# Per-batch software pipeline for the index-deduplication steps, with explicit program order on the tensor and vector engines and a reshaped slot permutation

A Trainium2 kernel in Tile, reviewed for correctness before it was run.

## The reference

~~~python
import numpy as np
def setup_inputs():
    batch, seq, dim = 32, 512, 1024
    return {
        "x": np.random.randn(batch, seq, dim).astype(np.float32),
        "indices": np.random.randint(0, seq, (batch, 128)).astype(np.int32),
    }
def reference(x: np.ndarray, indices: np.ndarray) -> np.ndarray:
    batch = x.shape[0]
    result = np.zeros((batch, indices.shape[1], x.shape[2]), dtype=np.float32)
    for b in range(batch):
        result[b] = x[b, indices[b]]
    return result.astype(np.float32)
import numpy as _np_drawn
_drawn = setup_inputs
def setup_inputs():
    _np_drawn.random.seed(57895437)
    return _drawn()
~~~

## The kernel before

This version passed the check below.

~~~python
from contextlib import ExitStack
import concourse.bass as bass
import concourse.tile as tile
from concourse import mybir
from concourse._compat import with_exitstack
F32 = mybir.dt.float32
F16 = mybir.dt.float16
I32 = mybir.dt.int32
ALU = mybir.AluOpType
@with_exitstack
def kernel_body(ctx, tc, x, indices, out):
    nc = tc.nc
    B, S, D = x.shape
    N = indices.shape[1]
    HEAD, RING, FAR, AHEAD = 3, 8, 1024, 8
    assert S <= FAR
    const = ctx.enter_context(tc.tile_pool(name="const", bufs=1))
    ring = ctx.enter_context(tc.tile_pool(name="ring", bufs=1))
    rows = ctx.enter_context(tc.tile_pool(name="rows", bufs=1))
    pick = ctx.enter_context(tc.tile_pool(name="pick", bufs=1))
    junkp = ctx.enter_context(tc.tile_pool(name="junk", bufs=4))
    PS = bass.MemoryType.PSUM
    pbc = ctx.enter_context(tc.tile_pool(name="pbc", bufs=2, space=PS))
    psm = ctx.enter_context(tc.tile_pool(name="psm", bufs=2, space=PS))
    pout = ctx.enter_context(tc.tile_pool(name="pout", bufs=2, space=PS))
    first = const.tile([N, 1], indices.dtype, name="first")
    nc.sync.dma_start(out=first[:], in_=indices.rearrange("b n -> n b")[:, 0:1])
    v = const.tile([B, N], indices.dtype, name="v")
    nc.sync.dma_start(out=v[:], in_=indices)
    def low(t):
        return t[:].bitcast(I32).rearrange("p (n two) -> p n two", two=2)[:, :, 0]
    diff = const.tile([N, N], I32, name="diff")
    nc.gpsimd.iota(diff[:], pattern=[[1, N]], base=0, channel_multiplier=-1)
    rank = const.tile([N, 16, 8], I32, name="rank")
    for e in range(16):
        fold = 0
        for bit, col in enumerate((7, 5, 6, 3)):
            fold ^= col * (e >> bit & 1)
        steps = [[(-16 if fold >> bit & 1 else 16) << bit, 2] for bit in (2, 1, 0)]
        nc.gpsimd.iota(rank[:, e], pattern=steps, base=e + 16 * fold, channel_multiplier=0)
    shift = const.tile([N, 2, 16], I32, name="shift")
    nc.gpsimd.iota(shift[:], pattern=[[0, 2], [1, 16]], base=0, channel_multiplier=0)
    zero = const.tile([N, 1], F32, name="zero")
    nc.vector.memset(zero[:], 0.0)
    ident = const.tile([B, B], F16, name="ident")
    nc.vector.tensor_scalar(out=ident[:], in0=diff[:B, :B], scalar1=0, scalar2=None, op0=ALU.is_equal)
    below = const.tile([N, N], F16, name="below")
    nc.vector.tensor_scalar(out=below[:], in0=diff[:], scalar1=0, scalar2=None, op0=ALU.is_lt)
    above = const.tile([N, N], F16, name="above")
    turn = const.tile([N, N], F16, name="turn")
    nc.vector.tensor_copy(out=turn[:], in_=rank[:].rearrange("p e q -> p (e q)"))
    masks = nc.vector.tensor_scalar(out=above[:], in0=diff[:], scalar1=0, scalar2=None, op0=ALU.is_gt)
    vf = const.tile([B, N], F16, name="vf")
    with tc.issue_after(masks.ins):
        nc.vector.tensor_copy(out=vf[:], in_=low(v))
    tr = psm.tile([N, B], F32, name="sm")
    nc.tensor.matmul(tr[:], lhsT=vf[:], rhs=ident[:], start=True, stop=True)
    idxT = const.tile([N, B], I32, name="idxT")
    nc.vector.tensor_copy(out=idxT[:], in_=tr[:])
    idxF = const.tile([N, B], F32, name="idxF")
    nc.vector.tensor_copy(out=idxF[:], in_=tr[:])
    near = const.tile([N, B], F16, name="near")
    nc.vector.tensor_scalar(out=near[:], in0=tr[:], scalar1=float(-FAR), scalar2=None, op0=ALU.add)
    xf = x.flatten_outer_dims()
    of = out.flatten_outer_dims()
    def gather(dst, at, b, **kw):
        nc.gpsimd.indirect_dma_start(
            out=dst[:], out_offset=None,
            in_=xf[:], in_offset=bass.IndirectOffsetOnAxis(ap=at, axis=0),
            element_offset=b * S * D, **kw)
    blocks = [rows.tile([N, D], F32, name=f"block{b}") for b in range(B)]
    for b in range(HEAD):
        gather(blocks[b], first[:].bitcast(I32)[:, 0:1] if b == 0 else idxT[:, b:b + 1], b)
        nc.sync.dma_start(out=of[b * N:(b + 1) * N], in_=blocks[b][:])
    cnt = const.tile([N, B], F32, name="cnt")
    lead = const.tile([N, B], F32, name="lead")
    lead16 = const.tile([N, B], F16, name="lead16")
    nth = const.tile([N, B], I32, name="nth")
    slot = const.tile([N, B], F32, name="slot")
    atF = const.tile([N, B], F32, name="atF")
    at = const.tile([N, B], I32, name="at")
    spread = {}
    def prep(g0, g1):
        n, w = g1 - g0, slice(g0, g1)
        bc = pbc.tile([N, 4, N], F32, name="bc")
        for b in range(g0, g1):
            nc.tensor.matmul(bc[:, b - g0], lhsT=ident[:, b:b + 1].to_broadcast([B, N]),
                             rhs=vf[:], start=True, stop=True)
        for b in range(g0, g1):
            junk = junkp.tile([N, N], F16, name="junk")
            nc.vector.scalar_tensor_tensor(
                out=junk[:], in0=bc[:, b - g0], scalar=idxF[:, b:b + 1],
                in1=below[:], op0=ALU.is_equal, op1=ALU.mult, accum_out=cnt[:, b:b + 1])
        nc.vector.tensor_scalar(out=lead16[:, w], in0=cnt[:, w], scalar1=0.0, scalar2=None, op0=ALU.is_equal)
        nc.vector.tensor_scalar(out=lead[:, w], in0=cnt[:, w], scalar1=0.0, scalar2=None, op0=ALU.is_equal)
        sm = psm.tile([N, B], F32, name="sm")
        nc.tensor.matmul(sm[:, :n], lhsT=above[:], rhs=lead16[:, w], start=True, stop=True)
        nc.vector.tensor_copy(out=nth[:, w], in_=sm[:, :n])
        nc.vector.tensor_tensor(out=nth[:, w], in0=nth[:, w],
                                in1=shift[:].rearrange("p t s -> p (t s)")[:, w], op=ALU.bitwise_xor)
        nc.vector.tensor_copy(out=slot[:, w], in_=nth[:, w])
        for b in range(g0, g1):
            pack = junkp.tile([N, N], F16, name="pack")
            nc.vector.tensor_scalar(out=pack[:], in0=turn[:], scalar1=slot[:, b:b + 1],
                                    scalar2=lead[:, b:b + 1], op0=ALU.is_equal, op1=ALU.mult)
            last = nc.tensor.matmul(sm[:, 4 + b - g0:5 + b - g0], lhsT=pack[:], rhs=near[:, b:b + 1],
                                    start=True, stop=True)
        nc.vector.tensor_scalar(out=at[:, w], in0=sm[:, 4:4 + n], scalar1=float(FAR), scalar2=None, op0=ALU.add)
        nc.vector.tensor_scalar(out=atF[:, w], in0=sm[:, 4:4 + n], scalar1=float(FAR), scalar2=None, op0=ALU.add)
        for b in range(g0, g1):
            s = pick.tile([N, N], F32, name=f"s{b}")
            nc.vector.tensor_scalar(out=s[:], in0=bc[:, b - g0], scalar1=atF[:, b:b + 1],
                                    scalar2=None, op0=ALU.is_equal)
            spread[b] = s
        return last
    held = []
    for k in range(RING):
        u = ring.tile([N, D], F32, name=f"u{k}")
        nc.scalar.copy(out=u[:], in_=zero[:].to_broadcast([N, D]))
        held.append(u)
    groups = [(HEAD, HEAD + 2)] + [(g, min(g + 4, B)) for g in range(HEAD + 2, B, 4)]
    done = 0
    for b in range(HEAD, B):
        while done < len(groups) and groups[done][0] <= b + AHEAD:
            last = prep(*groups[done])
            done += 1
        u = held[(b - HEAD) % RING]
        gather(u, at[:, b:b + 1], b, bounds_check=S - 1, oob_is_err=False)
        ps = pout.tile([N, D], F32, name="ps")
        with tc.issue_after(last.ins):
            for h in range(2):
                nc.tensor.matmul(ps[:, h * 512:(h + 1) * 512], lhsT=spread[b][:],
                                 rhs=u[:, h * 512:(h + 1) * 512], start=True, stop=True)
        if b < HEAD + 10:
            nc.scalar.copy(out=blocks[b][:], in_=ps[:])
        else:
            nc.vector.tensor_copy(out=blocks[b][:, :512], in_=ps[:, :512])
            nc.scalar.copy(out=blocks[b][:, 512:], in_=ps[:, 512:])
        nc.sync.dma_start(out=of[b * N:(b + 1) * N], in_=blocks[b][:])
_INS = ['x', 'indices']
_OUTS = [((32, 128, 1024), 'float32')]
def kernel(**inputs):
    import numpy as _np
    import concourse.bacc as _bacc
    import concourse.tile as _tile
    from concourse import mybir as _mybir
    from concourse.bass_utils import run_bass_kernel_spmd as _run
    nc = _bacc.Bacc("TRN2", target_bir_lowering=False, num_devices=1)
    arrays, args = {}, []
    for name in _INS:
        a = _np.ascontiguousarray(inputs[name])
        if a.dtype.kind in "iu":
            a = a.astype(_np.int64)
        arrays[f"in_{name}_dram"] = a
        args.append(nc.dram_tensor(f"in_{name}_dram", a.shape, _mybir.dt.from_np(a.dtype), kind="ExternalInput").ap())
    for i, (shape, dtype) in enumerate(_OUTS):
        dt = _mybir.dt.from_np(_np.dtype(dtype))
        args.append(nc.dram_tensor(f"out_{i}_dram", shape, dt, kind="ExternalOutput").ap())
    with _tile.TileContext(nc) as tc:
        kernel_body(tc, *args)
    r = _run(nc, [arrays], core_ids=[0])
    got = tuple(r.results[0][f"out_{i}_dram"] for i in range(len(_OUTS)))
    return got[0]
~~~

## The change

The kernel gathers each distinct row of a batch once into a ring buffer, then spreads the rows to their output positions with a one-hot matmul. This version replaces the grouped `prep` with three per-batch stages, `step0`, `step1` and `step2`, staggered over trips. A small `InOrder` helper keeps TensorE and VectorE in written order, so the short preparation matmuls interleave with the large spreading ones. All `ps` evacuation moves to ScalarE, and the slot permutation is built with eight iotas instead of sixteen.

~~~diff
--- before.py
+++ after.py
@@ -6,14 +6,24 @@
 F32 = mybir.dt.float32
 F16 = mybir.dt.float16
 I32 = mybir.dt.int32
 ALU = mybir.AluOpType
+class InOrder:
+    def __init__(self, tc):
+        self.tc, self.last = tc, None
+    def __call__(self, do, *args, **kw):
+        if self.last is None:
+            self.last = do(*args, **kw)
+        else:
+            with self.tc.issue_after(self.last.ins):
+                self.last = do(*args, **kw)
+        return self.last
 @with_exitstack
 def kernel_body(ctx, tc, x, indices, out):
     nc = tc.nc
     B, S, D = x.shape
     N = indices.shape[1]
-    HEAD, RING, FAR, AHEAD = 3, 8, 1024, 8
+    HEAD, RING, FAR, AHEAD = 3, 8, 1024, 9
     assert S <= FAR
     const = ctx.enter_context(tc.tile_pool(name="const", bufs=1))
     ring = ctx.enter_context(tc.tile_pool(name="ring", bufs=1))
     rows = ctx.enter_context(tc.tile_pool(name="rows", bufs=1))
@@ -22,122 +32,134 @@
     PS = bass.MemoryType.PSUM
     pbc = ctx.enter_context(tc.tile_pool(name="pbc", bufs=2, space=PS))
     psm = ctx.enter_context(tc.tile_pool(name="psm", bufs=2, space=PS))
     pout = ctx.enter_context(tc.tile_pool(name="pout", bufs=2, space=PS))
+    pe, dve = InOrder(tc), InOrder(tc)
+    mm, v = nc.tensor.matmul, nc.vector
     first = const.tile([N, 1], indices.dtype, name="first")
     nc.sync.dma_start(out=first[:], in_=indices.rearrange("b n -> n b")[:, 0:1])
-    v = const.tile([B, N], indices.dtype, name="v")
-    nc.sync.dma_start(out=v[:], in_=indices)
-    def low(t):
-        return t[:].bitcast(I32).rearrange("p (n two) -> p n two", two=2)[:, :, 0]
+    vals = const.tile([B, N], indices.dtype, name="vals")
+    nc.sync.dma_start(out=vals[:], in_=indices)
     diff = const.tile([N, N], I32, name="diff")
     nc.gpsimd.iota(diff[:], pattern=[[1, N]], base=0, channel_multiplier=-1)
-    rank = const.tile([N, 16, 8], I32, name="rank")
-    for e in range(16):
+    rank = const.tile([N, 8, 16], I32, name="rank")
+    for e in range(8):
         fold = 0
-        for bit, col in enumerate((7, 5, 6, 3)):
+        for bit, col in enumerate((6, 5, 3)):
             fold ^= col * (e >> bit & 1)
         steps = [[(-16 if fold >> bit & 1 else 16) << bit, 2] for bit in (2, 1, 0)]
-        nc.gpsimd.iota(rank[:, e], pattern=steps, base=e + 16 * fold, channel_multiplier=0)
+        nc.gpsimd.iota(rank[:, e], pattern=[[1, 2]] + steps, base=2 * e + 16 * fold, channel_multiplier=0)
     shift = const.tile([N, 2, 16], I32, name="shift")
     nc.gpsimd.iota(shift[:], pattern=[[0, 2], [1, 16]], base=0, channel_multiplier=0)
+    shift = shift[:].rearrange("p t s -> p (t s)")
     zero = const.tile([N, 1], F32, name="zero")
-    nc.vector.memset(zero[:], 0.0)
+    dve(v.memset, zero[:], 0.0)
     ident = const.tile([B, B], F16, name="ident")
-    nc.vector.tensor_scalar(out=ident[:], in0=diff[:B, :B], scalar1=0, scalar2=None, op0=ALU.is_equal)
+    dve(v.tensor_scalar, out=ident[:], in0=diff[:B, :B], scalar1=0, scalar2=None, op0=ALU.is_equal)
     below = const.tile([N, N], F16, name="below")
-    nc.vector.tensor_scalar(out=below[:], in0=diff[:], scalar1=0, scalar2=None, op0=ALU.is_lt)
+    dve(v.tensor_scalar, out=below[:], in0=diff[:], scalar1=0, scalar2=None, op0=ALU.is_lt)
     above = const.tile([N, N], F16, name="above")
+    dve(v.tensor_scalar, out=above[:], in0=diff[:], scalar1=0, scalar2=None, op0=ALU.is_gt)
     turn = const.tile([N, N], F16, name="turn")
-    nc.vector.tensor_copy(out=turn[:], in_=rank[:].rearrange("p e q -> p (e q)"))
-    masks = nc.vector.tensor_scalar(out=above[:], in0=diff[:], scalar1=0, scalar2=None, op0=ALU.is_gt)
+    dve(v.tensor_copy, out=turn[:], in_=rank[:].rearrange("p e q -> p (e q)"))
     vf = const.tile([B, N], F16, name="vf")
-    with tc.issue_after(masks.ins):
-        nc.vector.tensor_copy(out=vf[:], in_=low(v))
+    dve(v.tensor_copy, out=vf[:],
+        in_=vals[:].bitcast(I32).rearrange("p (n two) -> p n two", two=2)[:, :, 0])
     tr = psm.tile([N, B], F32, name="sm")
-    nc.tensor.matmul(tr[:], lhsT=vf[:], rhs=ident[:], start=True, stop=True)
+    pe(mm, tr[:], lhsT=vf[:], rhs=ident[:], start=True, stop=True)
     idxT = const.tile([N, B], I32, name="idxT")
-    nc.vector.tensor_copy(out=idxT[:], in_=tr[:])
+    dve(v.tensor_copy, out=idxT[:], in_=tr[:])
     idxF = const.tile([N, B], F32, name="idxF")
-    nc.vector.tensor_copy(out=idxF[:], in_=tr[:])
+    dve(v.tensor_copy, out=idxF[:], in_=tr[:])
     near = const.tile([N, B], F16, name="near")
-    nc.vector.tensor_scalar(out=near[:], in0=tr[:], scalar1=float(-FAR), scalar2=None, op0=ALU.add)
+    dve(v.tensor_scalar, out=near[:], in0=tr[:], scalar1=float(-FAR), scalar2=None, op0=ALU.add)
     xf = x.flatten_outer_dims()
     of = out.flatten_outer_dims()
     def gather(dst, at, b, **kw):
         nc.gpsimd.indirect_dma_start(
             out=dst[:], out_offset=None,
             in_=xf[:], in_offset=bass.IndirectOffsetOnAxis(ap=at, axis=0),
             element_offset=b * S * D, **kw)
+    def store(b):
+        nc.sync.dma_start(out=of[b * N:(b + 1) * N], in_=blocks[b][:])
     blocks = [rows.tile([N, D], F32, name=f"block{b}") for b in range(B)]
     for b in range(HEAD):
         gather(blocks[b], first[:].bitcast(I32)[:, 0:1] if b == 0 else idxT[:, b:b + 1], b)
-        nc.sync.dma_start(out=of[b * N:(b + 1) * N], in_=blocks[b][:])
-    cnt = const.tile([N, B], F32, name="cnt")
-    lead = const.tile([N, B], F32, name="lead")
-    lead16 = const.tile([N, B], F16, name="lead16")
-    nth = const.tile([N, B], I32, name="nth")
-    slot = const.tile([N, B], F32, name="slot")
-    atF = const.tile([N, B], F32, name="atF")
-    at = const.tile([N, B], I32, name="at")
-    spread = {}
-    def prep(g0, g1):
-        n, w = g1 - g0, slice(g0, g1)
-        bc = pbc.tile([N, 4, N], F32, name="bc")
-        for b in range(g0, g1):
-            nc.tensor.matmul(bc[:, b - g0], lhsT=ident[:, b:b + 1].to_broadcast([B, N]),
-                             rhs=vf[:], start=True, stop=True)
-        for b in range(g0, g1):
-            junk = junkp.tile([N, N], F16, name="junk")
-            nc.vector.scalar_tensor_tensor(
-                out=junk[:], in0=bc[:, b - g0], scalar=idxF[:, b:b + 1],
-                in1=below[:], op0=ALU.is_equal, op1=ALU.mult, accum_out=cnt[:, b:b + 1])
-        nc.vector.tensor_scalar(out=lead16[:, w], in0=cnt[:, w], scalar1=0.0, scalar2=None, op0=ALU.is_equal)
-        nc.vector.tensor_scalar(out=lead[:, w], in0=cnt[:, w], scalar1=0.0, scalar2=None, op0=ALU.is_equal)
-        sm = psm.tile([N, B], F32, name="sm")
-        nc.tensor.matmul(sm[:, :n], lhsT=above[:], rhs=lead16[:, w], start=True, stop=True)
-        nc.vector.tensor_copy(out=nth[:, w], in_=sm[:, :n])
-        nc.vector.tensor_tensor(out=nth[:, w], in0=nth[:, w],
-                                in1=shift[:].rearrange("p t s -> p (t s)")[:, w], op=ALU.bitwise_xor)
-        nc.vector.tensor_copy(out=slot[:, w], in_=nth[:, w])
-        for b in range(g0, g1):
-            pack = junkp.tile([N, N], F16, name="pack")
-            nc.vector.tensor_scalar(out=pack[:], in0=turn[:], scalar1=slot[:, b:b + 1],
-                                    scalar2=lead[:, b:b + 1], op0=ALU.is_equal, op1=ALU.mult)
-            last = nc.tensor.matmul(sm[:, 4 + b - g0:5 + b - g0], lhsT=pack[:], rhs=near[:, b:b + 1],
-                                    start=True, stop=True)
-        nc.vector.tensor_scalar(out=at[:, w], in0=sm[:, 4:4 + n], scalar1=float(FAR), scalar2=None, op0=ALU.add)
-        nc.vector.tensor_scalar(out=atF[:, w], in0=sm[:, 4:4 + n], scalar1=float(FAR), scalar2=None, op0=ALU.add)
-        for b in range(g0, g1):
-            s = pick.tile([N, N], F32, name=f"s{b}")
-            nc.vector.tensor_scalar(out=s[:], in0=bc[:, b - g0], scalar1=atF[:, b:b + 1],
-                                    scalar2=None, op0=ALU.is_equal)
-            spread[b] = s
-        return last
+        store(b)
+    def table(name, dtype):
+        return const.tile([N, B], dtype, name=name)
+    cnt, lead, slot, atF = table("cnt", F32), table("lead", F32), table("slot", F32), table("atF", F32)
+    lead16, nth, at = table("lead16", F16), table("nth", I32), table("at", I32)
+    bcs, sms, spread = {}, {}, {}
+    def col(b):
+        return slice(b, b + 1)
+    def step0(b):
+        if not HEAD <= b < B:
+            return
+        if b == HEAD or b % 4 == 0:
+            bcs["now"] = pbc.tile([N, 4, N], F32, name="bc")
+        bcs[b] = bc = bcs["now"][:, b % 4]
+        pe(mm, bc, lhsT=ident[:, col(b)].to_broadcast([B, N]), rhs=vf[:], start=True, stop=True)
+        junk = junkp.tile([N, N], F16, name="junk")
+        dve(v.scalar_tensor_tensor, out=junk[:], in0=bc, scalar=idxF[:, col(b)], in1=below[:],
+            op0=ALU.is_equal, op1=ALU.mult, accum_out=cnt[:, col(b)])
+        dve(v.tensor_scalar, out=lead16[:, col(b)], in0=cnt[:, col(b)], scalar1=0.0, scalar2=None,
+            op0=ALU.is_equal)
+        dve(v.tensor_scalar, out=lead[:, col(b)], in0=cnt[:, col(b)], scalar1=0.0, scalar2=None,
+            op0=ALU.is_equal)
+    def step1(b):
+        if not HEAD <= b < B:
+            return
+        if b == HEAD or b % 8 == 0:
+            sms["now"] = psm.tile([N, B], F32, name="sm")
+        sms[b] = sm = sms["now"][:, 2 * (b % 8):2 * (b % 8) + 2]
+        pe(mm, sm[:, 0:1], lhsT=above[:], rhs=lead16[:, col(b)], start=True, stop=True)
+        dve(v.tensor_copy, out=nth[:, col(b)], in_=sm[:, 0:1])
+        dve(v.tensor_tensor, out=nth[:, col(b)], in0=nth[:, col(b)], in1=shift[:, col(b)],
+            op=ALU.bitwise_xor)
+        dve(v.tensor_copy, out=slot[:, col(b)], in_=nth[:, col(b)])
+        pack = junkp.tile([N, N], F16, name="pack")
+        dve(v.tensor_scalar, out=pack[:], in0=turn[:], scalar1=slot[:, col(b)],
+            scalar2=lead[:, col(b)], op0=ALU.is_equal, op1=ALU.mult)
+        bcs[b, "pack"] = pack
+    def step2(b):
+        if not HEAD <= b < B:
+            return
+        pe(mm, sms[b][:, 1:2], lhsT=bcs[b, "pack"][:], rhs=near[:, col(b)], start=True, stop=True)
+        dve(v.tensor_scalar, out=at[:, col(b)], in0=sms[b][:, 1:2], scalar1=float(FAR), scalar2=None,
+            op0=ALU.add)
+        dve(v.tensor_scalar, out=atF[:, col(b)], in0=sms[b][:, 1:2], scalar1=float(FAR), scalar2=None,
+            op0=ALU.add)
+        spread[b] = s = pick.tile([N, N], F32, name=f"s{b}")
+        dve(v.tensor_scalar, out=s[:], in0=bcs[b], scalar1=atF[:, col(b)], scalar2=None,
+            op0=ALU.is_equal)
+    def fetch(b):
+        if HEAD <= b < B:
+            gather(held[(b - HEAD) % RING], at[:, col(b)], b, bounds_check=S - 1, oob_is_err=False)
+    def steps(t):
+        step0(t)
+        step2(t - 2)
+        step1(t - 1)
     held = []
     for k in range(RING):
         u = ring.tile([N, D], F32, name=f"u{k}")
         nc.scalar.copy(out=u[:], in_=zero[:].to_broadcast([N, D]))
         held.append(u)
-    groups = [(HEAD, HEAD + 2)] + [(g, min(g + 4, B)) for g in range(HEAD + 2, B, 4)]
-    done = 0
+    def spread_rows(b):
+        ps = pout.tile([N, D], F32, name="ps")
+        for h in range(2):
+            pe(mm, ps[:, h * 512:(h + 1) * 512], lhsT=spread[b][:],
+               rhs=held[(b - HEAD) % RING][:, h * 512:(h + 1) * 512], start=True, stop=True)
+        nc.scalar.copy(out=blocks[b][:], in_=ps[:])
+        store(b)
+    for t in range(HEAD, HEAD + AHEAD + 2):
+        steps(t)
+        if t - 2 < HEAD + RING:
+            fetch(t - 2)
     for b in range(HEAD, B):
-        while done < len(groups) and groups[done][0] <= b + AHEAD:
-            last = prep(*groups[done])
-            done += 1
-        u = held[(b - HEAD) % RING]
-        gather(u, at[:, b:b + 1], b, bounds_check=S - 1, oob_is_err=False)
-        ps = pout.tile([N, D], F32, name="ps")
-        with tc.issue_after(last.ins):
-            for h in range(2):
-                nc.tensor.matmul(ps[:, h * 512:(h + 1) * 512], lhsT=spread[b][:],
-                                 rhs=u[:, h * 512:(h + 1) * 512], start=True, stop=True)
-        if b < HEAD + 10:
-            nc.scalar.copy(out=blocks[b][:], in_=ps[:])
-        else:
-            nc.vector.tensor_copy(out=blocks[b][:, :512], in_=ps[:, :512])
-            nc.scalar.copy(out=blocks[b][:, 512:], in_=ps[:, 512:])
-        nc.sync.dma_start(out=of[b * N:(b + 1) * N], in_=blocks[b][:])
+        spread_rows(b)
+        fetch(b + RING)
+        steps(b + AHEAD + 2)
 _INS = ['x', 'indices']
 _OUTS = [((32, 128, 1024), 'float32')]
 def kernel(**inputs):
     import numpy as _np
~~~

## The check

The check is the build for the chip, then a run in the instruction-level simulator with its race detector on. The run must end, and the outputs must be finite and agree with the reference within bounds. The ways it can end:

A. it passes
B. a data race: two accesses to the same memory (SBUF, PSUM or DRAM) that nothing orders, a PSUM bank conflict among them
C. a semaphore race: a wait that different increments can meet, or an increment or clear that is not ordered with a wait and can change what the wait sees
D. deadlock or hang: instructions wait on each other for ever, whether the build finds the cycle, the simulator stops, or the run times out
E. NaN or inf turns up in an output or on the way
F. wrong values: finite, but they differ from the reference by more than the check allows
G. a read of memory that was never written or still holds another tile's data, or an access out of bounds
H. the build refuses the kernel: no space, an operand or instruction that the hardware rules do not allow, or a check of the builder such as low-precision accumulation
I. the chip stops the program with an error

## The review, before the run

**Trip order.** The prologue runs t = 3..13.
- `steps(t)` issues `step0(t)`, `step2(t-2)`, `step1(t-1)`, so each batch meets its stages in order 0, 1, 2 on successive trips.
- `fetch(t-2)` with `t - 2 < HEAD + RING` covers batches 3..10, one per ring tile.
- In the main loop, trip b calls `fetch(b + 8)`. `step2(b+8)` ran on trip b-1, and for b = 3 it ran at t = 13. Every `at` column is therefore written before its gather.
- The last `step2(31)` runs at t = 33, b = 22, before `fetch(31)` at b = 23.
- `spread[b]` is nine batches ahead of its use.

**Ring reuse.** `spread_rows(b)` reads `held[(b - HEAD) % RING]` before `fetch(b + RING)` rewrites that tile, and Tile sees the write-after-read. Rows skipped by the bounds check keep zeros or earlier finite rows. Their row of `s` is zero, because no index equals 1024.

**`bc` slots (2 banks).** The groups are {3}, {4–7}, {8–11}, and so on.
- Group {8–11} starts at t = 8; {3} was last read by `step2(3)` at t = 5.
- Group {12–15} starts at t = 12; {4–7} was last read at t = 9.
- Later groups repeat this spacing, so no tile waits on a reader that comes later in the forced order. Only written quarters are read, including quarter 3 for batch 3.

**`sm` slots (2 banks).** `tr`, then {3–7}, {8–15}, {16–23}, {24–31}. The tile for 16 starts at t = 17, while {3–7} ended at t = 9. Columns `2 * (b % 8)` and the next one stay below 16 of 32.

**`ps`, `pack`, `junk`.** `ps` takes two banks twice, so PSUM uses 2 + 2 + 4 = 8 banks. At most two `pack` tiles are live against four slots. `junk` has no reader.

**Bank conflicts.** TensorE writes one quarter of a `bc` bank while VectorE wants another, and likewise in `sm`. Tile orders same-bank pairs within a tensor, in trace order. Each matmul is a complete group with `start=True, stop=True`. By the Trainium skill's "PSUM — Partial Sum Buffer" page, `first_mm` clears bits and not data, so neighbouring columns survive.

**Deadlock.** Data edges, bank edges and the `issue_after` edges all run forward in trace order. The slot waits checked above do too, so no cycle can form.

**Permutation.** `rank[:, e]` has 16 elements and the pattern is 2·2·2·2. Values are 2e + i + 16·(q ^ fold), with fold in 0..7, so `turn` is a permutation of 0..127. Four pattern dims fit the ISA's 4-D layout. `shift[:, col(b)]` is b mod 16, so the XOR stays within 0..127.

**Numerics.** f16 holds 0..511, -1024..-513 and 0..127 exactly. The fp32 one-hot matmul is unchanged. ScalarE already copied whole `ps` tiles for the early batches.

**Names.** `v`, `steps`, `col` and `shift` are rebound before their new uses. Explicit `name=` sets the tags, as the ring tiles already relied on. SBUF is about 180 KiB per partition, nearly as before.

**Least trusted place.** `with self.tc.issue_after(self.last.ins)` now joins pairs that also have true data dependencies, such as `nth` → xor → `slot` → `pack`. Previously it joined only independent instructions. If a NoSync edge replaced the tracked dependency, VectorE would read stale columns and the race detector would object. The edge is described as added, and Tile tracks data dependencies separately from each tile's access history, so the waits should remain. A smaller reliance is that every builder returns an object with `.ins`, which `tensor_scalar` and `matmul` already showed.

Chances: A 86%, B 4%, C 0.5%, D 3%, E 0.5%, F 2%, G 1%, H 2.5%, I 0.5%.

Forecast: A

## The result

The version passed the check. It also gave the right result on a Trainium2 chip.

## Why

The evidence is one pass and one right result on a chip. No earlier try and no run with a part removed is shown, so every slip below is marked "not run".

**Look-ahead.** Main trip b calls `fetch(b + RING)`, then `steps(b + AHEAD + 2)`, which contains `step2(b + 9)`. The prologue `range(HEAD, HEAD + AHEAD + 2)` covers t = 3..13, so `step2(11)` is traced before the first main `fetch`, which is `fetch(11)`. Each later `at` column is likewise written one trip before its gather. With the old `AHEAD` of 8 in this loop, the prologue would stop at t = 12 and `step2(10)`. Then `fetch(11)` would read `at[:, 11]` before `step2(11)` wrote it (not run).

**Ring tiles.** `spread_rows(b)` stands before `fetch(b + RING)`, and both use ring tile `(b - HEAD) % RING`. Tile makes the gather wait for the two matmuls. With the two lines swapped, the matmuls would depend on the newer gather and spread another batch's rows (not run). The zero fill also matters: a slot without a leader has `at` = 1024, the bounds check skips its row, and the matmul still multiplies whatever the row holds by zero. In the simulator a row never written holds NaN, and 0 × NaN is NaN (not run).

**PSUM slots under forced order.** `pe` and `dve` fix the order of TensorE and VectorE, so a first write that waits for a slot stops everything behind it. A `bc` group starting at batch g first writes at t = g. The last reader of the group two back is `step2(g-5)` at t = g-3, which is earlier in code. The `sm` tile for batches 16–23 first writes at t = 17, and the tile for 3–7 was last read at t = 9.

With `bufs=1` for `pbc` this would close a cycle. `step0(4)`'s matmul at t = 4 would be the waiter and batch 3's tile the holder. The holder's last reader, in `step2(3)` at t = 5, needs a matmul that `pe` places behind the waiter (not run).

**Shared banks.** TensorE writes one quarter of `bc` while VectorE needs another, and single columns of `sm` are written next to live ones. Tile serialises same-bank pairs of two engines within a tensor, in trace order. Each matmul is complete in itself with `start=True, stop=True`, so no partial sum is open when another matmul enters the bank.

**Order edges beside data edges.** `dve(...)` now joins pairs such as `nth` to the xor, and `slot` to `pack`, which also need completion waits. The `issue_after` edge is added to the tracked dependencies. Had it replaced them, unordered accesses would be expected (not run); the race detector reported none and the values agreed.

**Permutation.** Column 16e + 8i + q of `turn` holds 2e + i + 16·(q ^ fold), with fold between 0 and 7. Each of 0..127 occurs once, and xor with `shift` stays in that range, so each leader gets exactly one partition. If a leader's slot number were repeated in `turn`, its row would be summed twice, and if it were missing, that leader's output rows would be zero (not run). All values that pass through f16 are integers it holds exactly.

**Not settled.** The runs use one seed and one shape. They do not show whether the new order is faster, nor which waits Tile actually emitted.

## On a chip

The simulator does not by itself prove that a same-engine read sees finished data on silicon. The Trainium skill's page "VectorE: DVE Perf Modes" reports that a [P,1] statistic from `tensor_reduce` used as the next instruction's scalar is read stale without a semaphore; `slot` feeding `pack` has the same shape, with a copy as the producer. Here the chip gave the right result, but the emitted waits are not shown, so that they are what protected it rests on the description of Tile and not on a printed instruction stream.

## The review in hindsight

The forecast was right. The deciding step was the trip count: "`step2(b+8)` ran on trip b-1, and for b = 3 it ran at t = 13", together with the slot distances for `bc` and `sm`. Those are two places where a staggered loop in forced order can read too early or lock up, and both were closed with numbers.

The review named `issue_after` over truly dependent pairs as least trusted, and the clean race detector supports its reading that the edge adds to the tracked waits.

One statement was loose: "Previously it joined only independent instructions." In the earlier kernel the last trip puts batch 31's spreading matmuls after `last`, which is the `pack` matmul their `s` tile derives from through VectorE. There was no direct pair, but they were not independent. The forecast did not hang on it.

## What to carry to other kernels

When grouped work is turned into staggered per-item stages, write down the trip on which each column is produced and the trip on which it is consumed, at the prologue's end and at the first and last main trips. A look-ahead constant that was enough for the old loop may be one short for the new one. When engine order is forced, check for each reused slot that the last reader of the old tile stands earlier in code than the first write of the new one, and that no instruction the reader needs is queued behind that write.
